# Moving the compression-weight setup on the tensor and vector engines into the dense feed-forward loop, and trimming clock-keeping matmuls

A Trainium2 kernel in raw Bass, reviewed for correctness before it was run.

## The reference

~~~python
import jax, jax.numpy as jnp
from jax import lax
import numpy as np
D_MODEL = 1024
BATCH = 1
SEQ = 256
DEPTH = 2
DEC_BATCH = 8
DEC_SEQ = 1
PAST_LEN = 1024
PAGE_SIZE = 128
N_POOL_LAYERS = (DEPTH + 1) // 2
N_NSA_LAYERS = DEPTH // 2
POOL_WINDOWS = (2, 4, 8, 16)
N_POOL_GROUPS = len(POOL_WINDOWS)
POOL_GROUP = D_MODEL // N_POOL_GROUPS
POOL_BUF = max(POOL_WINDOWS) - 1
N_HEADS = 16
HEAD_DIM = D_MODEL // N_HEADS
N_KV_HEADS = 4
GQA = N_HEADS // N_KV_HEADS
CMP_BLOCK = 32
SLC_BLOCK = 64
SLC_TOPK = 16
WINDOW = 512
Q_BLOCK = 64
N_BRANCH = 3
KV_W = N_KV_HEADS * HEAD_DIM
Q_W = N_HEADS * HEAD_DIM
NSA_IN_COLS = Q_W + 6 * KV_W + N_BRANCH * N_HEADS
FORCE_BONUS = 1000.0
D_FF = 3584
N_EXPERTS = 8
TOP_K = 2
EPS = 1e-6
NEG = -1e30
kernel_name = 'pool_nsa_hybrid_decode_step'
def rmsnorm(x, g):
    xf = x.astype(jnp.float32)
    y = xf * lax.rsqrt(jnp.mean(xf * xf, axis=-1, keepdims=True) + EPS)
    return (y * g.astype(jnp.float32)).astype(x.dtype)
def alibi_slopes():
    h = jnp.arange(1, N_HEADS + 1, dtype=jnp.float32)
    return jnp.exp2(-8.0 * h / N_HEADS).reshape(N_KV_HEADS, GQA)
def masked_softmax(s, mask, axes):
    s = jnp.where(mask, s, NEG)
    m = jnp.max(s, axis=axes, keepdims=True)
    p = jnp.where(mask, jnp.exp(s - m), 0.0)
    return p / jnp.maximum(jnp.sum(p, axis=axes, keepdims=True), 1e-30)
def pool_mix(h, buf, w_pool, pool_scale):
    B, Q, D = h.shape
    P = buf.shape[1]
    full = jnp.concatenate([buf, h], axis=1)
    c = jnp.pad(jnp.cumsum(full.astype(jnp.float32), axis=1), ((0, 0), (1, 0), (0, 0)))
    end = P + 1 + jnp.arange(Q)
    c_end = c[:, end]
    parts = []
    for g, w in enumerate(POOL_WINDOWS):
        sl = slice(g * POOL_GROUP, (g + 1) * POOL_GROUP)
        start = jnp.maximum(end - w, 0)
        cnt = (end - start).astype(jnp.float32)[None, :, None]
        parts.append((c_end[..., sl] - c[:, start, sl]) / cnt)
    pooled = (jnp.concatenate(parts, axis=-1) - h.astype(jnp.float32)).astype(h.dtype)
    mixed = jnp.einsum('bqgc,gce->bqge', pooled.reshape(B, Q, N_POOL_GROUPS, POOL_GROUP), w_pool)
    y = mixed.reshape(B, Q, D) * pool_scale
    return y, full[:, -POOL_BUF:]
def nsa_project(h, w_in):
    B, L, _ = h.shape
    z = h @ w_in
    q = z[..., :Q_W].reshape(B, L, N_KV_HEADS, GQA, HEAD_DIM)
    kv = z[..., Q_W:Q_W + 6 * KV_W].reshape(B, L, 6, N_KV_HEADS, HEAD_DIM)
    gates = jax.nn.sigmoid(z[..., Q_W + 6 * KV_W:].astype(jnp.float32)).reshape(B, L, N_BRANCH, N_KV_HEADS, GQA)
    return q, kv, gates
def compress(x, w_cmp):
    B, L = x.shape[:2]
    nc = L // CMP_BLOCK
    xb = x[:, :nc * CMP_BLOCK].reshape(B, nc, CMP_BLOCK, N_KV_HEADS, HEAD_DIM)
    return jnp.einsum('bnckd,ck->bnkd', xb, w_cmp)
def to_slc_blocks(x):
    B, L = x.shape[:2]
    ns = -(-L // SLC_BLOCK)
    x = jnp.pad(x, ((0, 0), (0, ns * SLC_BLOCK - L), (0, 0), (0, 0)))
    return x.reshape(B, ns, SLC_BLOCK, N_KV_HEADS, HEAD_DIM).transpose(0, 3, 1, 2, 4)
def nsa_attend(q, gates, q_pos, kc, vc, ks, vs, kw, vw, w_pos):
    f32 = jnp.float32
    scale = HEAD_DIM ** -0.5
    slopes = alibi_slopes()
    tq = q_pos.astype(f32)
    B, Q = q.shape[:2]
    nc = kc.shape[1]
    c_idx = jnp.arange(nc)
    c_end = (c_idx + 1) * CMP_BLOCK - 1
    c_mid = c_idx.astype(f32) * CMP_BLOCK + (CMP_BLOCK - 1) / 2
    s_c = jnp.einsum('bqkgd,bckd->bkgqc', q, kc, preferred_element_type=f32) * scale \
        - slopes[:, :, None, None] * (tq[:, None] - c_mid[None, :])
    p_c = masked_softmax(s_c, c_end[None, :] <= q_pos[:, None], -1)
    o_c = jnp.einsum('bkgqc,bckd->bqkgd', p_c, vc)
    ns = ks.shape[2]
    r = SLC_BLOCK // CMP_BLOCK
    imp = jnp.pad(p_c.sum(axis=2), ((0, 0), (0, 0), (0, 0), (0, ns * r - nc)))
    imp = imp.reshape(B, N_KV_HEADS, Q, ns, r).sum(-1)
    blk = q_pos // SLC_BLOCK
    j = jnp.arange(ns)[None, :]
    valid = j <= blk[:, None]
    forced = (j == 0) | (j == blk[:, None]) | (j == blk[:, None] - 1)
    score = jnp.where(valid, imp + jnp.where(forced, FORCE_BONUS, 0.0), -1.0)
    _, idx = lax.top_k(score, min(SLC_TOPK, ns))
    gather = jax.vmap(jax.vmap(lambda blocks, ids: blocks[ids]))
    gk = gather(ks, idx)
    gv = gather(vs, idx)
    pos = idx[..., None] * SLC_BLOCK + jnp.arange(SLC_BLOCK)
    dist = (tq[:, None, None] - pos.astype(f32))[:, :, None]
    s_s = jnp.einsum('bqkgd,bkqnsd->bkgqns', q, gk, preferred_element_type=f32) * scale \
        - slopes[:, :, None, None, None] * dist
    mask_s = (pos <= q_pos[:, None, None])[:, :, None]
    p_s = masked_softmax(s_s, mask_s, (-2, -1))
    o_s = jnp.einsum('bkgqns,bkqnsd->bqkgd', p_s, gv)
    wp = w_pos[None, :]
    tp = q_pos[:, None]
    s_w = jnp.einsum('bqkgd,bwkd->bkgqw', q, kw, preferred_element_type=f32) * scale \
        - slopes[:, :, None, None] * (tq[:, None] - w_pos.astype(f32)[None, :])
    mask_w = (wp <= tp) & (tp - wp < WINDOW) & (wp >= 0)
    p_w = masked_softmax(s_w, mask_w, -1)
    o_w = jnp.einsum('bkgqw,bwkd->bqkgd', p_w, vw)
    o = gates[:, :, 0, :, :, None] * o_c + gates[:, :, 1, :, :, None] * o_s + gates[:, :, 2, :, :, None] * o_w
    return o.astype(q.dtype)
def nsa_prompt(h, w_in, w_cmp_k, w_cmp_v, w_o):
    B, L, _ = h.shape
    q, kv, gates = nsa_project(h, w_in)
    kc = compress(kv[:, :, 0], w_cmp_k)
    vc = compress(kv[:, :, 1], w_cmp_v)
    ks = to_slc_blocks(kv[:, :, 2])
    vs = to_slc_blocks(kv[:, :, 3])
    kwp = jnp.pad(kv[:, :, 4:6], ((0, 0), (WINDOW, 0), (0, 0), (0, 0), (0, 0)))
    nqb = L // Q_BLOCK
    qb = q.reshape(B, nqb, Q_BLOCK, N_KV_HEADS, GQA, HEAD_DIM).transpose(1, 0, 2, 3, 4, 5)
    gb = gates.reshape(B, nqb, Q_BLOCK, N_BRANCH, N_KV_HEADS, GQA).transpose(1, 0, 2, 3, 4, 5)
    def one_block(args):
        qi, gi, i = args
        t0 = i * Q_BLOCK
        q_pos = t0 + jnp.arange(Q_BLOCK)
        band = lax.dynamic_slice_in_dim(kwp, t0, WINDOW + Q_BLOCK, axis=1)
        w_pos = t0 - WINDOW + jnp.arange(WINDOW + Q_BLOCK)
        return nsa_attend(qi, gi, q_pos, kc, vc, ks, vs, band[:, :, 0], band[:, :, 1], w_pos)
    o = lax.map(one_block, (qb, gb, jnp.arange(nqb)))
    o = o.transpose(1, 0, 2, 3, 4, 5).reshape(B, L, Q_W)
    wb = min(WINDOW, L)
    return o @ w_o, kv[:, :, :4], kv[:, L - wb:, 4:6]
def nsa_sample(h, past, win_buf, w_in, w_cmp_k, w_cmp_v, w_o):
    B, Q, _ = h.shape
    q, kv, gates = nsa_project(h, w_in)
    P = past.shape[1]
    full = jnp.concatenate([past, kv[:, :, :4]], axis=1)
    kc = compress(full[:, :, 0], w_cmp_k)
    vc = compress(full[:, :, 1], w_cmp_v)
    ks = to_slc_blocks(full[:, :, 2])
    vs = to_slc_blocks(full[:, :, 3])
    wb = win_buf.shape[1]
    win = jnp.concatenate([win_buf, kv[:, :, 4:6]], axis=1)
    w_pos = P - wb + jnp.arange(wb + Q)
    q_pos = P + jnp.arange(Q)
    o = nsa_attend(q, gates, q_pos, kc, vc, ks, vs, win[:, :, 0], win[:, :, 1], w_pos)
    keep = min(WINDOW, wb + Q)
    return o.reshape(B, Q, Q_W) @ w_o, kv[:, :, :4], win[:, wb + Q - keep:]
def swiglu(h, wg, wu, wd):
    return (jax.nn.silu(h @ wg) * (h @ wu)) @ wd
def moe(h, w_router, wg, wu, wd):
    logits = (h @ w_router).astype(jnp.float32)
    top_v, top_i = lax.top_k(logits, TOP_K)
    wts = jax.nn.softmax(top_v, axis=-1)
    gate = jnp.sum(jax.nn.one_hot(top_i, N_EXPERTS, dtype=jnp.float32) * wts[..., None], axis=-2)
    acc = jnp.zeros(h.shape, jnp.float32)
    for e in range(N_EXPERTS):
        acc = acc + gate[..., e, None] * swiglu(h, wg[e], wu[e], wd[e])
    return acc.astype(h.dtype)
def setup_inputs(seed: int = 0) -> dict:
    key = jax.random.key(seed)
    k = jax.random.split(key, 24)
    f32 = jnp.float32
    n_pages = PAST_LEN // PAGE_SIZE
    n_used = DEC_BATCH * n_pages
    n_phys = n_used + n_used // 4
    win_buf = min(WINDOW, PAST_LEN)
    def nrm(kk, shape, s):
        return jax.random.normal(kk, shape, f32) * s
    page_table = jax.random.permutation(k[5], n_phys)[:n_used].astype(jnp.int32).reshape(DEC_BATCH, n_pages)
    return {
        'x_prompt': nrm(k[0], (BATCH, SEQ, D_MODEL), 1.0),
        'x_sample': nrm(k[1], (DEC_BATCH, DEC_SEQ, D_MODEL), 1.0),
        'state_pool': nrm(k[2], (N_POOL_LAYERS, DEC_BATCH, POOL_BUF, D_MODEL), 1.0),
        'cache_kv': nrm(k[3], (N_NSA_LAYERS, n_phys, PAGE_SIZE, 4, N_KV_HEADS, HEAD_DIM), 1.0),
        'state_win': nrm(k[4], (N_NSA_LAYERS, DEC_BATCH, win_buf, 2, N_KV_HEADS, HEAD_DIM), 1.0),
        'page_table': page_table,
        'norm_mix': 1.0 + nrm(k[6], (DEPTH, D_MODEL), 0.05),
        'w_pool': nrm(k[7], (N_POOL_LAYERS, N_POOL_GROUPS, POOL_GROUP, POOL_GROUP), POOL_GROUP ** -0.5),
        'pool_scale': 0.5 + nrm(k[8], (N_POOL_LAYERS, D_MODEL), 0.05),
        'w_nsa_in': nrm(k[9], (N_NSA_LAYERS, D_MODEL, NSA_IN_COLS), D_MODEL ** -0.5),
        'w_cmp_k': (1.0 + nrm(k[10], (N_NSA_LAYERS, CMP_BLOCK, N_KV_HEADS), 0.1)) / CMP_BLOCK,
        'w_cmp_v': (1.0 + nrm(k[11], (N_NSA_LAYERS, CMP_BLOCK, N_KV_HEADS), 0.1)) / CMP_BLOCK,
        'w_nsa_out': nrm(k[12], (N_NSA_LAYERS, Q_W, D_MODEL), Q_W ** -0.5),
        'norm_ffn': 1.0 + nrm(k[13], (DEPTH, D_MODEL), 0.05),
        'w_ffn_gate': nrm(k[14], (N_POOL_LAYERS, D_MODEL, D_FF), D_MODEL ** -0.5),
        'w_ffn_up': nrm(k[15], (N_POOL_LAYERS, D_MODEL, D_FF), D_MODEL ** -0.5),
        'w_ffn_down': nrm(k[16], (N_POOL_LAYERS, D_FF, D_MODEL), D_FF ** -0.5),
        'w_router': nrm(k[17], (N_NSA_LAYERS, D_MODEL, N_EXPERTS), D_MODEL ** -0.5),
        'w_moe_gate': nrm(k[18], (N_NSA_LAYERS, N_EXPERTS, D_MODEL, D_FF), D_MODEL ** -0.5),
        'w_moe_up': nrm(k[19], (N_NSA_LAYERS, N_EXPERTS, D_MODEL, D_FF), D_MODEL ** -0.5),
        'w_moe_down': nrm(k[20], (N_NSA_LAYERS, N_EXPERTS, D_FF, D_MODEL), D_FF ** -0.5),
        'norm_final': 1.0 + nrm(k[21], (D_MODEL,), 0.05),
    }
def reference(x_prompt, x_sample, state_pool, cache_kv, state_win, page_table,
              norm_mix, w_pool, pool_scale, w_nsa_in, w_cmp_k, w_cmp_v, w_nsa_out,
              norm_ffn, w_ffn_gate, w_ffn_up, w_ffn_down,
              w_router, w_moe_gate, w_moe_up, w_moe_down, norm_final):
    xp, xs = x_prompt, x_sample
    pool_p, pool_s, kv_p, kv_s, win_p, win_s = [], [], [], [], [], []
    for i in range(DEPTH):
        j = i // 2
        hp = rmsnorm(xp, norm_mix[i])
        hs = rmsnorm(xs, norm_mix[i])
        if i % 2 == 0:
            yp, sp = pool_mix(hp, hp[:, :0], w_pool[j], pool_scale[j])
            ys, ss = pool_mix(hs, state_pool[j], w_pool[j], pool_scale[j])
            pool_p.append(sp)
            pool_s.append(ss)
        else:
            yp, kp, wp = nsa_prompt(hp, w_nsa_in[j], w_cmp_k[j], w_cmp_v[j], w_nsa_out[j])
            past = cache_kv[j, page_table]
            past = past.reshape(page_table.shape[0], -1, 4, N_KV_HEADS, HEAD_DIM)
            ys, ksn, wsn = nsa_sample(hs, past, state_win[j], w_nsa_in[j], w_cmp_k[j], w_cmp_v[j], w_nsa_out[j])
            kv_p.append(kp)
            kv_s.append(ksn)
            win_p.append(wp)
            win_s.append(wsn)
        xp = xp + yp
        xs = xs + ys
        hp = rmsnorm(xp, norm_ffn[i])
        hs = rmsnorm(xs, norm_ffn[i])
        if i % 2 == 0:
            xp = xp + swiglu(hp, w_ffn_gate[j], w_ffn_up[j], w_ffn_down[j])
            xs = xs + swiglu(hs, w_ffn_gate[j], w_ffn_up[j], w_ffn_down[j])
        else:
            xp = xp + moe(hp, w_router[j], w_moe_gate[j], w_moe_up[j], w_moe_down[j])
            xs = xs + moe(hs, w_router[j], w_moe_gate[j], w_moe_up[j], w_moe_down[j])
    y_prompt = rmsnorm(xp, norm_final)
    y_sample = rmsnorm(xs, norm_final)
    return (y_prompt, y_sample, jnp.stack(pool_p), jnp.stack(pool_s), jnp.stack(kv_p), jnp.stack(kv_s), jnp.stack(win_p), jnp.stack(win_s))
_drawn_inputs = setup_inputs
def setup_inputs(seed=0):
    import zlib
    import numpy as np
    out = dict(_drawn_inputs(seed))
    spreads = {}
    factors = {'w_cmp_k': 8.0, 'w_cmp_v': 6.163}
    for name, (base, spread) in spreads.items():
        noise = np.random.default_rng([zlib.crc32(name.encode()), seed]).standard_normal(out[name].shape)
        drawn = base * np.exp(spread * noise) if base else spread * noise
        out[name] = __import__('jax').numpy.asarray(drawn.astype(out[name].dtype))
    for name, factor in factors.items():
        out[name] = (out[name] * factor).astype(out[name].dtype)
    return out
~~~

## The kernel before

This version passed the check below.

Parts that the change does not touch are left out, as marked.

~~~python
from contextlib import ExitStack
import numpy as np
import concourse.bass as bass
from concourse import mybir
F32 = mybir.dt.float32
I32 = mybir.dt.int32
ALU = mybir.AluOpType
ACT = mybir.ActivationFunctionType
AX = mybir.AxisListType.X
P = 128
D = 1024
NC = D // P
TP = 256
TS = 8
T = TP + TS
EPS = 1e-6
NEG = -1e30
POOL_WINDOWS = (2, 4, 8, 16)
POOL_BUF = 15
NH, NKV, GQA, HD = 16, 4, 4, 64
KVW = NKV * HD
QW = NH * HD
PAST = 1024
PAGE = 128
NPAGE = PAST // PAGE
CMP = 32
NCMP_P = TP // CMP
NCMP_D = PAST // CMP
SLC = 64
NSLC_D = PAST // SLC
WIN = 512
FORCE = 1000.0
SCALE = HD ** -0.5
DFF = 3584
NE = 8
FG = 512
NG = DFF // FG
FS = FG // P
NSLOT = 7
TILE = NC * FG
CAP = T // 3
NTC = 3
MAXI = NE + 8
EXPERT_TILES = 3 * NG
USES_BEFORE = 4
SLOPES = np.exp2(-8.0 * np.arange(1, NH + 1, dtype=np.float32) / NH).astype(np.float32)
# ... lines 47 to 91 left out
class Steps:
# ... lines 93 to 104 left out
    def end(self):
        assert self.n - self.start == self.per, (self.n - self.start, self.per)
        self.it = None
def bc(ap, axis, n):
    shape = list(ap.shape)
    shape.insert(axis, n)
    return ap.unsqueeze(axis).to_broadcast(shape)
def build(nc, x_prompt, x_sample, state_pool, cache_kv, state_win, page_table, norm_mix, w_pool, pool_scale,
# ... lines 113 to 117 left out
    with ctx:
        def sb(name, shape, dt=F32):
            return ctx.enter_context(nc.sbuf_tensor(name, shape, dt))
        def sem(name):
            return ctx.enter_context(nc.semaphore(name))
# ... lines 123 to 145 left out
        wkT = sb("wkT", [P, 2, 2, CMP])
        wb = sb("wb", [P, 2, NKV, 4])
        AR = 15800
        arena = sb("arena", [P, AR])
        banks = ctx.enter_context(nc.psum_tensor("banks", [P, 8, 512], F32))
# ... lines 151 to 179 left out
        KC_, VC_, KS_, VS_, KW_, VW_ = range(6)
# ... lines 181 to 195 left out
        KT = kt_f.rearrange("p (s t) -> p s t", s=2)
# ... lines 197 to 200 left out
        PR = PR_f.rearrange("p (s r t) -> p s r t", s=4, r=2)
        PT = PT_f.rearrange("p (s t) -> p s t", s=3)
        pst = pst_f.rearrange("p (s n r) -> p s n r", s=4, n=4)
        NEG_MAX, SUM, INV_SUM, WEIGHT = range(4)
# ... lines 205 to 224 left out
        eps = sb("eps", [P, 1])
        consts_in, vecs_in, xin, xsin, states_in, wpool_in, router_in, wgates_in, wcmp_in, pages_in = (
            sem(n) for n in ("consts_in", "vecs_in", "xin", "xsin", "states_in", "wpool_in", "router_in", "wgates_in",
                             "wcmp_in", "pages_in"))
        tile_in = [sem(f"tile_in{s}") for s in range(NSLOT)]
        kb_in = [sem(f"kb_in{i}") for i in range(3)]
        stored, rows_moved, kw_in = sem("stored"), sem("rows_moved"), sem("kw_in")
        xt_ps, xt_act, xt_dve, st_ps, st_sb, vec_ps, vec_sb, wkT_ps, wkT_sb, wb_ready = (
            sem(n) for n in ("xt_ps", "xt_act", "xt_dve", "st_ps", "st_sb", "vec_ps", "vec_sb", "wkT_ps", "wkT_sb",
                             "wb_ready"))
        sq_ready, ms_ready, rms_ready, h_ready = (sem(n) for n in ("sq_ready", "ms_ready", "rms_ready", "h_ready"))
        po_ps, po_sb, pooled, mixed, pool_added = (sem(n) for n in ("po_ps", "po_sb", "pooled", "mixed", "pool_added"))
        gu_ps, silu_done, hid_done, down_ps, ffn_added = (sem(n) for n in (
            "gu_ps", "silu_done", "hid_done", "down_ps", "ffn_added"))
# ... lines 239 to 265 left out
        N_PROJ = 21
        UNITS = 6 * TS
# ... lines 268 to 286 left out
        GCOL = QW + 6 * KVW
# ... lines 288 to 408 left out
        def _(gp):
            for s, w in enumerate((w_cmp_k, w_cmp_v)):
                for q in range(4):
                    gp.dma_start(wn[CMP * q:CMP * (q + 1), s, :], w[0]).then_inc(wcmp_in, 16)
            with nc.allow_non_contiguous_dma(reason="256 numbers"):
                for s, w in enumerate((w_cmp_k, w_cmp_v)):
                    gp.dma_start(wcT[:, s, :], w[0].rearrange("c k -> k c")).then_inc(wcmp_in, 16)
            gp.dma_start(new_pool_sample[0, :, 0:POOL_BUF - 1], state_pool[0, :, 1:POOL_BUF]).then_inc(stored, 16)
            gp.wait_ge(po_sb, 2)
# ... lines 418 to 437 left out
        def _(pe):
            def norm_sums(k):
                for c in range(NC):
                    pe.wait_ge(sq_ready, NC * k + c + 1)
                    last = mm(banks[:, 0, 0:T], ones, sq[:, c], start=(c == 0), stop=(c == NC - 1))
                last.then_inc(ms_ready, 1)
            def h_chunk(k, c):
                pe.wait_ge(h_ready, NC * k + c + 1)
            def keep_clock(n, bank):
                for _ in range(n):
                    mm(banks[:, bank, :], ones, cst[:, 0:512], start=True, stop=True)
            pe.wait_ge(ident_in, 16)
            pe.wait_ge(xin, 16)
            pe.wait_ge(xsin, 16)
            for c in range(NC):
                for j in range(2):
                    tr(banks[:, c, j * P:(j + 1) * P], x_nat[:, j, c * P:(c + 1) * P], ident)
                tr(banks[:, c, TP:T], xs_nat[0:TS, c * P:(c + 1) * P], ident[0:TS, 0:TS]).then_inc(xt_ps, 1)
            pe.wait_ge(vecs_in, 6 * 16)
            pe.wait_ge(xt_dve, 3)
            tr(banks[:, 2, 0:48], vec_rows[:, :], ident[0:48, 0:48]).then_inc(vec_ps, 1)
            norm_sums(0)
            n_state = TS * POOL_BUF
            pe.wait_ge(states_in, 16)
            for c in range(NC):
                last = tr(banks[:, 1 + 2 * (c // 4), (c % 4) * n_state:(c % 4 + 1) * n_state],
                          st_nat[0:n_state, c * P:(c + 1) * P], ident[0:n_state, 0:n_state])
                if c % 4 == 3:
                    last.then_inc(st_ps, 1)
            pe.wait_ge(xt_dve, 4)
            for c in range(NC):
                h_chunk(0, c)
                last = tr(banks[0:POOL_BUF + TS, 5 + c // 4, (c % 4) * P:(c % 4 + 1) * P],
                          hT[:, c, TP - POOL_BUF:T], ident)
                if c % 4 == 3:
                    last.then_inc(po_ps, 1)
            pe.wait_ge(consts_in, 16)
            keep_clock(4, 7)
            pe.wait_ge(wpool_in, 4 * 16)
            pe.wait_ge(st_sb, 2)
            pe.wait_ge(vec_sb, 1)
            pe.wait_ge(xt_dve, 3)
            pe.wait_ge(po_sb, 2)
            for g in range(4):
                pe.wait_ge(pooled, g + 1)
                for e in range(2):
                    for c in range(2):
                        last = mm(banks[:, 2 * g + e, 0:T], wpool[:, g, c, e * P:(e + 1) * P], pl[:, 2 * g + c],
                                  start=(c == 0), stop=(c == 1))
                    last.then_inc(mixed, 1)
            norm_sums(1)
            pe.wait_ge(wcmp_in, 10 * 16)
            pe.wait_ge(pool_added, 5)
            for a in range(2):
                last = mm(banks[:, 4, 64 * a:64 * (a + 1)], K("k_rows", NKV)[:, P * a:P * (a + 1)],
                          wcT[:, :, :].rearrange("k s c -> k (s c)"), start=True, stop=True)
            last.then_inc(wkT_ps, 1)
            keep_clock(5, 7)
            def dense_up(g):
                for s in range(FS):
                    u = FS * g + s
                    if u >= 2:
                        pe.wait_ge(hid_done, u - 1)
                    for kind in range(2):
                        t = 3 * g + kind
                        if s == 0:
                            wait_tile(pe, t)
                        w = slot_view(t % NSLOT, "up")
                        for c in range(NC):
                            if u == 0 and kind == 0:
                                h_chunk(1, c)
                            last = mm(banks[:, 2 * kind + u % 2, 0:T], w[:, c, s * P:(s + 1) * P], hT[:, c],
                                      start=(c == 0), stop=(c == NC - 1))
                    last.then_inc(gu_ps, 1)
            def dense_down(g):
                if g == 0:
                    pe.wait_ge(wkT_sb, 1)
                t = 3 * g + 2
                wait_tile(pe, t)
                pe.wait_ge(hid_done, FS * (g + 1))
                w = slot_view(t % NSLOT, "down")
                for d in range(NC):
                    u = NC * g + d
                    if u >= 4:
                        pe.wait_ge(ffn_added, u - 3)
                    for s in range(FS):
                        last = mm(banks[:, 4 + u % 4, 0:T], w[:, s, d * P:(d + 1) * P], hid[:, g % 2, s],
                                  start=(s == 0), stop=(s == FS - 1))
                    last.then_inc(down_ps, 1)
            for g in range(NG + 1):
                if g < NG:
                    dense_up(g)
                if g:
                    dense_down(g - 1)
            norm_sums(2)
            keep_clock(3, 7)
            for n in range(N_PROJ):
                if n >= 4:
                    pe.wait_ge(proj_dve if n % 2 else proj_act, (n - 4) // 2 + 1)
                if n in (12, 16):
                    pe.wait_ge(wq_ready, 2 * ((n - 12) // 4 + 1))
                if n == N_PROJ - 1:
                    pe.wait_ge(wgates_in, 16)
                    w, rows = w_gates[:, :, :], 48
                else:
                    t = KV_TILE0 + n // 4
                    if n % 4 == 0 and n < 12:
                        wait_tile(pe, t)
                    w, rows = slot_view(t % NSLOT, "up"), P
                for c in range(NC):
                    if n == 0:
                        h_chunk(2, c)
                    if n == N_PROJ - 1:
                        lhs = w[:, c, :]
                    elif n < 12:
                        lhs = w[:, c, (n % 4) * P:(n % 4 + 1) * P]
                    else:
                        at = c * FG + (n - 12) % GQA * P
                        lhs = wq[(n - 12) // GQA][:, at:at + P]
                    last = mm(banks[0:rows, n % 4, 0:T], lhs, hT[:, c], start=(c == 0), stop=(c == NC - 1))
                last.then_inc(proj_ps, 1)
            pe.wait_ge(cp_ready, 3)
            for a in range(2):
                last = tr(banks[0:NCMP_P, 7, P * a:P * (a + 1)], vcp[:, a, :], ident)
            last.then_inc(vcp_ps, 1)
            pe.wait_ge(proj_act, 6)
            pe.wait_ge(proj_dve, 6)
            for w in range(9):
                j, quad = divmod(w, 3)
                rows = P if j < 2 else TS
                if w == 3:
                    pe.wait_ge(vcp_sb, 1)
                if w >= 4:
                    pe.wait_ge(nat_dve if w % 2 else nat_act, (w - 4) // 2 + 1)
                for c in range(4):
                    last = tr(banks[0:rows, 4 + w % 4, c * P:(c + 1) * P], zkv[:, 4 * quad + c, j * P:j * P + rows],
                              ident)
                last.then_inc(nat_ps, 1)
            pe.wait_ge(proj_act, 11)
            pe.wait_ge(nat_dve, 3)
            for j in range(3):
# ... lines 579 to 582 left out
            pe.wait_ge(proj_dve, 10)
            mm(banks[:, 2, 0:KVW], K("blk_of", NCMP_P), vcn_p[0:NCMP_P, :], start=True, stop=True).then_inc(rep_ps, 1)
            pe.wait_ge(qz_ready, 1)
            pe.wait_ge(wb_ready, 1)
            for r, kind in enumerate((KS_, KW_)):
                for a in range(2):
                    mm(banks[:, 3, TS * r:TS * (r + 1)], qa[:, a], zkv[:, 2 * kind + a, TP:T],
                       start=(r == 0 and a == 0), stop=(a == 1), skip_group_check=True)
            pe.wait_ge(nat_act, 5)
            pe.wait_ge(gate_e, 1)
            def key_unit(n):
# ... lines 594 to 609 left out
                last.then_inc(kt_ps, 1)
            def prompt_compressed(quarter):
                a = quarter // 2
                if quarter == 0:
                    pe.wait_ge(kc_sb, 2)
                for g in range(2 * (quarter % 2), 2 * (quarter % 2) + 2):
                    for i in range(2):
                        at = ((a * GQA + g) * 2 + i) * 2 * NCMP_P
                        last = mm(banks[:, 7, at:at + 2 * NCMP_P], qT[:, a, g, i * P:(i + 1) * P],
                                  kcz[:, a].rearrange("p k n -> p (k n)"), start=True, stop=True)
                if quarter == 3:
                    last.then_inc(cs_ps, 1)
            def unit_scores(n):
# ... lines 623 to 625 left out
                if n == 4:
                    pe.wait_ge(vcz_ready, 2)
                mm(banks[:, bank, :], qz[:, a, b], KT[:, n % 2], start=(b == 0 and a == 0),
                   stop=(b == TS - 1 and a == 1), skip_group_check=True).then_inc(sc_done, 1)
            def compress_half(m, s):
                b, hf = divmod(m, 2)
# ... lines 632 to 636 left out
                for pg in range(4):
                    for a in range(2):
                        at = ((s * NPAGE + 4 * hf + pg) * 2 + a) * 8
                        last = mm(banks[:, 6 + b % 2, at:at + 8], v[:, pg, s * KVW + P * a:s * KVW + P * (a + 1)],
                                  wb[:, s, 2 * a:2 * a + 2, :], start=True, stop=True)
                if s == 1:
                    last.then_inc(comp_ps, 1)
            def compressed_scores(b):
                pe.wait_ge(kc_sb, b + 1)
                for a in range(2):
                    last = mm(banks[:, 3, 32:32 + NCMP_D], qz[:, a, b], kcT[:, b % 2, a],
                              start=False, stop=(b == TS - 1 and a == 1), skip_group_check=True)
                last.then_inc(kc_used, 1)
            pe.wait_ge(nat_act, 4)
            pe.wait_ge(nat_dve, 4)
            keep_clock(3, 0)
            for n in range(UNITS):
                key_unit(n)
# ... lines 655 to 669 left out
            pe.wait_ge(gates_ready, 1)
            mm(banks[:, 6, 64:112], K("spread_b", TS), gn[0:TS, 2, :], start=True, stop=True).then_inc(gd_ps, 1)
            pe.wait_ge(dec_read, 1)
            for b in range(TS):
# ... lines 674 to 678 left out
            pe.wait_ge(imp_in, 1)
            mm(banks[:, 6, 0:NSLC_D], K("same_kv"), sm16[:, 0:NSLC_D], start=True, stop=True).then_inc(imp_ps, 1)
            def where(n):
                m, r = divmod(n, 4)
# ... lines 683 to 685 left out
            def prompt_scores(n):
# ... lines 687 to 689 left out
                for r, kind in enumerate((KS_, KW_)):
                    last = mm(banks[:, 4 + n % 2, 256 * r:256 * r + P * (i + 1)], qT[half, a, g, i * P:(i + 1) * P],
                              zkv[half, 2 * kind + a, 0:P * (i + 1)], start=True, stop=True)
                last.then_inc(ps_ps, 1)
            def prompt_transposes(n):
# ... lines 695 to 703 left out
            def prompt_values(n):
                m, a, g, k2, i, half = where(n)
                if n % 4 == 0:
                    if m >= 2:
                        pe.wait_ge(o_sb, m - 1)
                    mm(banks[:, m % 2, 0:TP], vcz[:, m], pcT, start=True, stop=False, skip_group_check=True)
                pe.wait_ge(pt_sb, n + 1)
                for r, kind in enumerate((VS_, VW_)):
                    for t in range(i + 1):
                        at = (r * (i + 1) + t) * P
                        c0 = kind * KVW + (2 * a + k2) * HD
                        last = mm(banks[half, m % 2, i * P:(i + 1) * P], kvn[:, t, c0:c0 + HD],
                                  PT[:, n % 3, at:at + P], start=False, stop=(r == 1 and t == i),
                                  skip_group_check=True)
                last.then_inc(pv_done, 1)
            def decode_values(b, quarter):
                n = 2 * TS + b
                if quarter == 0:
                    pe.wait_ge(kb_in[n % 3], kb_value(n))
                    if b >= 2:
                        pe.wait_ge(od_sb, b - 1)
                hs = slice(NH * b, NH * (b + 1))
                out = banks[0:NH, 6 + b % 2, 0:KVW]
                if quarter == 0:
                    for r, kind in enumerate((VS_, VW_)):
                        mm(out, PnT[0:TS, r, hs], kvs[0:TS, kind * KVW:(kind + 1) * KVW], start=(r == 0), stop=False)
                    mm(out, PcT[0:NCMP_D, hs], vcn[0:NCMP_D, b, :], start=False, stop=False)
                for c in range(3 * quarter, 3 * quarter + 3):
                    prob = PsT[:, c, hs] if c < 8 else PwT[:, c - 8, hs]
                    last = mm(out, prob, kbuf[n % 3][:, c * KVW:(c + 1) * KVW], start=False, stop=(c == 11))
                if quarter == 3:
                    last.then_inc(od_ps, 1)
            def decode_outputs(b):
# ... lines 737 to 742 left out
            for n in range(36):
                if n < 32:
                    prompt_scores(n)
                if n == 1:
                    keep_clock(7, 7)
                    pe.wait_ge(vcn_sb, 4)
                    pe.wait_ge(dprob, 1)
# ... lines 750 to 773 left out
            for c in range(NC):
                if c >= 4:
                    pe.wait_ge(wo_added, c - 3)
                for m in range(8):
                    a, g = divmod(m, GQA)
                    last = mm(banks[:, 4 + c % 4, 0:T],
                              slot_view((O_TILE0 + a) % NSLOT, "down")[:, g, c * P:(c + 1) * P], hT[:, m],
                              start=(m == 0), stop=(m == 7))
                last.then_inc(wo_ps, 1)
            norm_sums(3)
            pe.wait_ge(wo_added, 7)
            keep_clock(5, 6)
            for c in range(NC):
                h_chunk(3, c)
            pe.wait_ge(router_in, 16)
            for j in range(NTC):
                for c in range(NC):
                    last = mm(banks[0:CAP, 6, NE * j:NE * (j + 1)], hT[:, c, j * CAP:(j + 1) * CAP], router[:, c, :],
                              start=(c == 0), stop=(c == NC - 1))
            last.then_inc(lg_ps, 1)
            for w in range(6):
# ... lines 795 to 797 left out
                last.then_inc(xn_ps, 1)
            keep_clock(2, 7)
            pe.wait_ge(sel_ready, 1)
            for j in range(NTC):
                for q in range(j + 1):
                    mm(banks[0:CAP, 6, 32 + NE * j:32 + NE * (j + 1)],
                       K("before", CAP) if q == j else ones[0:CAP, 0:CAP], sel[0:CAP, q], start=(q == 0), stop=(q == j))
            for q in range(NTC):
                last = mm(banks[:, 6, 64:64 + NE], ones[0:CAP, :], sel[0:CAP, q], start=(q == 0), stop=(q == NTC - 1))
            last.then_inc(pos_ps, 1)
            def gather():
                for c in range(NC):
                    for j in range(NTC):
                        last = mm(banks[:, 6 + c // 4, (c % 4) * CAP:(c % 4 + 1) * CAP],
                                  xn[0:CAP, j, c * P:(c + 1) * P], Pm[0:CAP, j, :], start=(j == 0), stop=(j == NTC - 1))
                last.then_inc(xe_ps, 1)
            keep_clock(4, 7)
            pe.wait_ge(xn_act, 3)
            pe.wait_ge(xn_dve, 3)
# ... lines 817 to 819 left out
            gather()
            keep_clock(1, 2)
            def expert_up(i, g):
                if g == 0:
# ... lines 824 to 828 left out
                for kind in range(2):
                    wait_expert_tile(pe, i, 3 * g + kind)
                    w = slot_view((3 * g + kind) % NSLOT, "up")
                    for s in range(FS):
                        for c in range(NC):
                            last = mm(banks[:, 2 * kind + g % 2, s * CAP:(s + 1) * CAP], w[:, c, s * P:(s + 1) * P],
                                      xe[:, c], start=(c == 0), stop=(c == NC - 1))
                last.then_inc(mgu_ps, 1)
            def expert_down(i, g):
# ... lines 838 to 840 left out
                for hf in range(2):
                    for s in range(FS):
                        last = mm(banks[0:CAP, 4 + hf, :], mh[:, g % 2, s], w[:, s, 512 * hf:512 * (hf + 1)],
                                  start=(g == 0 and s == 0), stop=(g == NG - 1 and s == FS - 1))
                last.then_inc(mdn_ps, 1)
            OUT_BANKS = (6, 7, 1, 3)
            with pe.Fori(0, count) as i:
# ... lines 848 to 861 left out
                for c in range(NC):
                    if c >= 4:
                        pe.wait_ge(so_added, i * NC + (NC + c - 3))
                    mm(banks[:, OUT_BANKS[c % 4], 0:T], ynat[0:CAP, c * P:(c + 1) * P], GT[0:CAP, :],
                       start=True, stop=True).then_inc(so_ps, 1)
            norm_sums(4)
            keep_clock(6, 7)
            for w in (0, 2, 4, 1, 3, 5):
                j, hf = divmod(w, 2)
# ... lines 871 to 877 left out
        def _(act):
# ... lines 879 to 896 left out
            for hf in range(2):
                act.wait_ge(po_ps, hf + 1)
                nc.scalar.copy(pool_out[0:POOL_BUF + TS, 512 * hf:512 * (hf + 1)],
                               banks[0:POOL_BUF + TS, 5 + hf, :]).then_inc(po_sb, 1)
            norm(1, pool_added)
            for u in range(FS * NG):
                act.wait_ge(gu_ps, u + 1)
# ... lines 904 to 1000 left out
        def _(dve):
            V = nc.vector
            tt, ts, stt, red = V.tensor_tensor, V.tensor_scalar, V.scalar_tensor_tensor, V.tensor_reduce
            step = Steps(dve, dve_steps)
            def norm(k, v):
                dve.wait_ge(rms_ready, k + 1)
                step(V.reciprocal(rstd[:, :], rms[:, :]))
                step.settle()
                for c in range(NC):
                    stt(hT[:, c], xT[:, c], vecT[:, v, c:c + 1], rstd[:, :], ALU.mult, ALU.mult).then_inc(h_ready, 1)
            V.memset(eps[:, :], EPS).then_inc(eps_ready, 1)
            for c in range(0, NC, 2):
                dve.wait_ge(xt_ps, c + 1)
                V.tensor_copy(xT[:, c], banks[:, c, 0:T]).then_inc(xt_dve, 1)
            dve.wait_ge(vec_ps, 1)
            V.tensor_copy(vecT[:, :, :].rearrange("p v c -> p (v c)"), banks[:, 2, 0:48]).then_inc(vec_sb, 1)
            dve.wait_ge(vec_sb, 1)
            dve.wait_ge(xt_dve, 4)
            dve.wait_ge(xt_act, 4)
            norm(0, V_MIX0)
            dve.wait_ge(h_ready, NC)
            dve.wait_ge(ms_ready, 1)
            dve.wait_ge(consts_in, 16)
            h = hT[:, :, 0:TP]
            for src, dst, shift in ((h, s2, 1), (s2[:, 2:8], s4, 2), (s4[:, 2:6], s8, 4), (s8[:, 2:4], s16, 8)):
                step(tt(dst[:, :, shift:], src[:, :, shift:], src[:, :, 0:TP - shift], ALU.add))
                step(V.tensor_copy(dst[:, :, 0:shift], src[:, :, 0:shift]))
                step.settle()
            dve.wait_ge(st_sb, 2)
            for g, (s, w) in enumerate(zip((s2, s4[:, 0:2], s8[:, 0:2], s16), POOL_WINDOWS)):
                cs = slice(2 * g, 2 * g + 2)
                s = s[:, 0:2]
                step(stt(pl[:, cs, 0:TP], s, 1.0 / w, h[:, cs], ALU.mult, ALU.subtract))
                e = edge_f[:, 0:2 * (w - 1)].rearrange("p (c t) -> p c t", c=2)
                step(tt(e, s[:, :, 0:w - 1], bc(K("inv_cnt")[:, 0:w - 1], 1, 2), ALU.mult))
                step(red(ssum, stT[:, cs, :, 16 - w:], AX, ALU.add))
                step.settle()
                step(tt(pl[:, cs, 0:w - 1], e, h[:, cs, 0:w - 1], ALU.subtract))
                step(tt(ssum, ssum, hT[:, cs, TP:T], ALU.add))
                step.settle()
                stt(pl[:, cs, TP:T], ssum, 1.0 / w, hT[:, cs, TP:T], ALU.mult, ALU.subtract).then_inc(pooled, 1)
                dve.wait_ge(pooled, g + 1)
            for c in range(NC):
                dve.wait_ge(mixed, c + 1)
                stt(xT[:, c], banks[:, c, 0:T], vecT[:, V_POOL, c:c + 1], xT[:, c], ALU.mult, ALU.add
                    ).then_inc(pool_added, 1)
            dve.wait_ge(pool_added, NC)
            dve.wait_ge(po_ps, 2)
            norm(1, V_FFN0)
            dve.wait_ge(wkT_ps, 1)
            V.tensor_copy(wkT[:, :, :, :].rearrange("p a s c -> p (a s c)"), banks[:, 4, 0:128]).then_inc(wkT_sb, 1)
            tt(wb[:, :, :, :].rearrange("p s k n -> p (s k) n"),
               bc(wn[:, :, :].rearrange("p s k -> p (s k)"), 2, 4), bc(K("quarter"), 1, 8), ALU.mult).then_inc(wb_ready, 1)
            def dense_adds(g):
                for d in range(NC):
                    u = NC * g + d
                    dve.wait_ge(down_ps, u + 1)
                    if g:
                        dve.wait_ge(ffn_added, u - NC + 1)
                    tt(xT[:, d], banks[:, 4 + u % 4, 0:T], xT[:, d], ALU.add).then_inc(ffn_added, 1)
            for g in range(NG + 1):
                if g < NG:
                    for s in range(FS):
                        u = FS * g + s
                        dve.wait_ge(silu_done, u + 1)
                        if g >= 2 and s == 0:
                            dve.wait_ge(down_ps, NC * (g - 1))
                        tt(hid[:, g % 2, s], sg[:, u % 2], banks[:, 2 + u % 2, 0:T], ALU.mult).then_inc(hid_done, 1)
                if g:
                    dense_adds(g - 1)
            dve.wait_ge(ffn_added, NC * NG)
            norm(2, V_MIX1)
            def order_queries(q):
                wait_tile(dve, Q_TILE0 + q)
                src = slot_view(Q_SLOT0 + q, "up").rearrange("p c (k g d) -> p c k g d", k=2, g=GQA)
                dst = wq[q].rearrange("p (c g k d) -> p c g k d", c=NC, g=GQA, k=2)
                if q:
                    dve.wait_ge(wq_ready, 2)
                for k2 in range(2):
                    V.tensor_copy(dst[:, :, :, k2, :], src[:, :, k2]).then_inc(wq_ready, 1)
            dve.wait_ge(qz_zero, 3)
            def compress_prompt():
                dve.wait_ge(proj_act, 2)
                dve.wait_ge(proj_dve, 2)
                for s, kind in enumerate((KC_, VC_)):
                    for a in range(2):
                        at = (2 * s + a) * TP
                        step(tt(sc_s[:, at:at + TP].rearrange("p (n c) -> p n c", n=NCMP_P),
                                zkv[:, 2 * kind + a, 0:TP].rearrange("p (n c) -> p n c", n=NCMP_P),
                                bc(wkT[:, a, s, :], 1, NCMP_P), ALU.mult))
                step.settle()
                red(vcp, sc_s[:, 2 * TP:4 * TP].rearrange("p (a n c) -> p a n c", a=2, n=NCMP_P), AX, ALU.add
                    ).then_inc(cp_ready, 1)
                for k2 in range(2):
                    half = slice(HD * k2, HD * (k2 + 1))
                    red(kcz[half, :, k2], sc_s[half, 0:2 * TP].rearrange("p (a n c) -> p a n c", a=2, n=NCMP_P), AX,
                        ALU.add).then_inc(cp_ready, 1)
            order_queries(0)
            for n in range(1, N_PROJ, 2):
                if n == 7:
                    order_queries(1)
                if n == 13:
                    compress_prompt()
                dve.wait_ge(proj_ps, n + 1)
                if n < 12:
                    V.tensor_copy(zkv[:, n], banks[:, n % 4, 0:T]).then_inc(proj_dve, 1)
                else:
# ... lines 1108 to 1119 left out
            for a in range(2):
                for k2 in range(2):
# ... lines 1122 to 1124 left out
                    step(V.tensor_copy(dst, qT[HD * k2:HD * (k2 + 1), a, :, TP:T].rearrange("p g b -> p b g")))
                    own = qa[HD * k2:HD * (k2 + 1), a].rearrange("p (b k g) -> p b k g", b=TS, k=NKV)[:, :, 2 * a + k2]
                    last = V.tensor_copy(own, qT[HD * k2:HD * (k2 + 1), a, :, TP:T].rearrange("p g b -> p b g"))
            last.then_inc(qz_ready, 1)
# ... lines 1129 to 1135 left out
            def compressed_softmax():
# ... lines 1137 to 1145 left out
                step.settle()
                tt(pc3, pc3, bc(spread[:, 0:32], 2, NCMP_P), ALU.subtract).then_inc(cs_in, 1)
            def repeat_values():
                dve.wait_ge(rep_ps, 1)
                for a in range(2):
                    src = bc(banks[:, 2, P * a:P * (a + 1)].rearrange("p (k d) -> p k d", k=2), 1, GQA)
                    mask = bc(K("head_of")[:, 8 * a:8 * (a + 1)].rearrange("p (g k) -> p g k", g=GQA), 3, HD)
                    tt(vcz[:, 4 * a:4 * (a + 1)].rearrange("p g (k d) -> p g k d", k=2), src, mask, ALU.mult
                       ).then_inc(vcz_ready, 1)
            def compressed_weights():
                dve.wait_ge(cs_exp, 1)
                for i in range(2):
                    step(tt(pcp[:, i], pcp[:, i], bc(K("cmp_mask")[:, 8 * i:8 * (i + 1)], 1, NH), ALU.mult))
                step.settle()
                step(red(spread[:, 0:32], pc3, AX, ALU.add))
# ... lines 1161 to 1167 left out
                step.settle()
                tt(pc3, pc3, bc(spread[:, 0:32], 2, NCMP_P), ALU.mult).then_inc(cs_w, 1)
            for n in range(1, UNITS, 2):
                dve.wait_ge(kt_ps, n + 1)
# ... lines 1172 to 1198 left out
            def prompt_max(n):
# ... lines 1200 to 1202 left out
                if n >= 4:
                    dve.wait_ge(pt_ps, n - 3)
                stt(PR[:, n % 4, :, 0:width], bc(K("dist_p")[:, TP - width:TP], 1, 2), float(SLOPES[hd]),
                    banks[:, 4 + n % 2, :].rearrange("p (r t) -> p r t", r=2)[:, :, 0:width], ALU.mult, ALU.add
                    ).then_inc(ps_in, 1)
                dve.wait_ge(ps_in, n + 1)
                red(pst[:, n % 4, NEG_MAX], PR[:, n % 4, :, 0:width], AX, ALU.max, negate=True).then_inc(ps_max, 1)
            dve.wait_ge(sc_done, UNITS)
            dve.wait_ge(kc_used, TS)
# ... lines 1212 to 1217 left out
            step(V.memset(sc_w[:, 0:1], NEG))
            step(tt(pn[:, :, :], banks[:, 3, 0:2 * TS].rearrange("p (r b) -> p r b", r=2), bc(K("is_b"), 1, 2),
                    ALU.mult))
            step.settle()
# ... lines 1222 to 1224 left out
            dve.wait_ge(dec_read, 1)
            red(sm[:, 0:1], sc_c, AX, ALU.max, negate=True).then_inc(dec_max, 1)
            dve.wait_ge(gd_ps, 1)
            step(tt(gd, banks[:, 6, 64:112].rearrange("p (r h) -> p r h", r=3), bc(K("is_head"), 1, 3), ALU.mult))
            step.settle()
            step(red(gdec, gd, AX, ALU.add))
# ... lines 1231 to 1249 left out
            s3 = sc_s[:, 0:PAST].rearrange("p (j t) -> p j t", t=SLC)
            step(tt(s3, s3, bc(sm16[:, 48:64], 2, SLC), ALU.add))
            step.settle()
            step(red(sm[:, 1:2], sc_s, AX, ALU.max, negate=True))
            red(sm[:, 2:3], sc_w, AX, ALU.max, negate=True).then_inc(dec_max, 1)
            prompt_max(0)
            prompt_max(1)
# ... lines 1257 to 1267 left out
            def prompt_weights(n):
# ... lines 1269 to 1276 left out
                step.settle()
                tt(PR[:, o, :, 0:width], PR[:, o, :, 0:width], bc(pst[:, o, WEIGHT], 2, width), ALU.mult
                   ).then_inc(pw_ready, 1)
            for n in range(37):
# ... lines 1281 to 1302 left out
            R = slice(0, CAP)
# ... lines 1304 to 1307 left out
            step.settle()
            order3 = bc(K("e_order", CAP), 1, NTC)
            for r, (src, oh) in enumerate(((lg, oh1), (l2, oh2))):
                m = top[:, 3 * r:3 * r + 3]
                step(red(m, src[R], AX, ALU.max))
                step.settle()
                step(tt(eq[R], src[R], bc(m, 2, NE), ALU.is_equal))
                step.settle()
                step(tt(eq[R], eq[R], order3, ALU.mult))
                step.settle()
                step(red(top[:, 9:12], eq[R], AX, ALU.max))
                step.settle()
                step(tt(oh[R], eq[R], bc(top[:, 9:12], 2, NE), ALU.is_equal))
                step.settle()
                if r == 0:
# ... lines 1323 to 1336 left out
            step(tt(top[:, 18:21], top[:, 15:18], top[:, 6:9], ALU.mult))
            step(tt(oh1[R], oh1[R], bc(top[:, 15:18], 2, NE), ALU.mult))
            step.settle()
            step(tt(oh2[R], oh2[R], bc(top[:, 18:21], 2, NE), ALU.mult))
            step.settle()
            for r in range(3):
# ... lines 1343 to 1402 left out
INPUTS = ["x_prompt", "x_sample", "state_pool", "cache_kv", "state_win", "page_table", "norm_mix", "w_pool",
          "pool_scale", "w_nsa_in", "w_cmp_k", "w_cmp_v", "w_nsa_out", "norm_ffn", "w_ffn_gate", "w_ffn_up",
          "w_ffn_down", "w_router", "w_moe_gate", "w_moe_up", "w_moe_down", "norm_final"]
OUTPUTS = [(1, TP, D), (TS, 1, D), (1, 1, POOL_BUF, D), (1, TS, POOL_BUF, D), (1, 1, TP, 4, NKV, HD),
           (1, TS, 1, 4, NKV, HD), (1, 1, TP, 2, NKV, HD), (1, TS, WIN, 2, NKV, HD)]
def kernel(**inputs):
# ... lines 1409 to 1412 left out
    for name in INPUTS:
        a = np.ascontiguousarray(inputs[name])
        arrays["in_" + name] = a
        args.append(nc.dram_tensor("in_" + name, a.shape, mybir.dt.from_np(a.dtype), kind="ExternalInput").ap())
    table = np.concatenate(list(constants().values()), axis=1)
    arrays["in_consts"] = table
    args.append(nc.dram_tensor("in_consts", table.shape, F32, kind="ExternalInput").ap())
    for i, shape in enumerate(OUTPUTS):
        args.append(nc.dram_tensor(f"out_{i}", shape, F32, kind="ExternalOutput").ap())
# ... lines 1422 to 1425 left out
~~~

## The change

The two small matmuls that spread the compression weights over partitions, and the vector work that evacuates them and builds `wb`, sat between the second norm and the first feed-forward matmul. The change moves them behind the first feed-forward group, where the weights are still early enough for their consumers. The tensor engine can then start the dense matmuls as soon as `hT` is ready. The filler matmuls that keep the clock up are cut from five to three after `norm_sums(1)` and dropped after `norm_sums(2)`.

~~~diff
--- before.py
+++ after.py
@@ -485,15 +485,9 @@
                         last = mm(banks[:, 2 * g + e, 0:T], wpool[:, g, c, e * P:(e + 1) * P], pl[:, 2 * g + c],
                                   start=(c == 0), stop=(c == 1))
                     last.then_inc(mixed, 1)
             norm_sums(1)
-            pe.wait_ge(wcmp_in, 10 * 16)
-            pe.wait_ge(pool_added, 5)
-            for a in range(2):
-                last = mm(banks[:, 4, 64 * a:64 * (a + 1)], K("k_rows", NKV)[:, P * a:P * (a + 1)],
-                          wcT[:, :, :].rearrange("k s c -> k (s c)"), start=True, stop=True)
-            last.then_inc(wkT_ps, 1)
-            keep_clock(5, 7)
+            keep_clock(3, 7)
             def dense_up(g):
                 for s in range(FS):
                     u = FS * g + s
                     if u >= 2:
@@ -526,12 +520,18 @@
                     last.then_inc(down_ps, 1)
             for g in range(NG + 1):
                 if g < NG:
                     dense_up(g)
+                if g == 0:
+                    pe.wait_ge(wcmp_in, 10 * 16)
+                    pe.wait_ge(pool_added, 5)
+                    for a in range(2):
+                        last = mm(banks[:, 4, 64 * a:64 * (a + 1)], K("k_rows", NKV)[:, P * a:P * (a + 1)],
+                                  wcT[:, :, :].rearrange("k s c -> k (s c)"), start=True, stop=True)
+                    last.then_inc(wkT_ps, 1)
                 if g:
                     dense_down(g - 1)
             norm_sums(2)
-            keep_clock(3, 7)
             for n in range(N_PROJ):
                 if n >= 4:
                     pe.wait_ge(proj_dve if n % 2 else proj_act, (n - 4) // 2 + 1)
                 if n in (12, 16):
@@ -1046,20 +1046,21 @@
                     ).then_inc(pool_added, 1)
             dve.wait_ge(pool_added, NC)
             dve.wait_ge(po_ps, 2)
             norm(1, V_FFN0)
-            dve.wait_ge(wkT_ps, 1)
-            V.tensor_copy(wkT[:, :, :, :].rearrange("p a s c -> p (a s c)"), banks[:, 4, 0:128]).then_inc(wkT_sb, 1)
-            tt(wb[:, :, :, :].rearrange("p s k n -> p (s k) n"),
-               bc(wn[:, :, :].rearrange("p s k -> p (s k)"), 2, 4), bc(K("quarter"), 1, 8), ALU.mult).then_inc(wb_ready, 1)
             def dense_adds(g):
                 for d in range(NC):
                     u = NC * g + d
                     dve.wait_ge(down_ps, u + 1)
                     if g:
                         dve.wait_ge(ffn_added, u - NC + 1)
                     tt(xT[:, d], banks[:, 4 + u % 4, 0:T], xT[:, d], ALU.add).then_inc(ffn_added, 1)
             for g in range(NG + 1):
+                if g == 1:
+                    dve.wait_ge(wkT_ps, 1)
+                    V.tensor_copy(wkT[:, :, :, :].rearrange("p a s c -> p (a s c)"), banks[:, 4, 0:128]).then_inc(wkT_sb, 1)
+                    tt(wb[:, :, :, :].rearrange("p s k n -> p (s k) n"),
+                       bc(wn[:, :, :].rearrange("p s k -> p (s k)"), 2, 4), bc(K("quarter"), 1, 8), ALU.mult).then_inc(wb_ready, 1)
                 if g < NG:
                     for s in range(FS):
                         u = FS * g + s
                         dve.wait_ge(silu_done, u + 1)
~~~

## The check

The check is the build for the chip, then a run in the instruction-level simulator with its race detector on. The run must end, and the outputs must be finite and agree with the reference within bounds. The ways it can end:

A. it passes
B. a data race: two accesses to the same memory (SBUF, PSUM or DRAM) that nothing orders, a PSUM bank conflict among them
C. a semaphore race: a wait that different increments can meet, or an increment or clear that is not ordered with a wait and can change what the wait sees
D. deadlock or hang: instructions wait on each other for ever, whether the build finds the cycle, the simulator stops, or the run times out
E. NaN or inf turns up in an output or on the way
F. wrong values: finite, but they differ from the reference by more than the check allows
G. a read of memory that was never written or still holds another tile's data, or an access out of bounds
H. the build refuses the kernel: no space, an operand or instruction that the hardware rules do not allow, or a check of the builder such as low-precision accumulation
I. the chip stops the program with an error

## The review, before the run

**Wait cycle between PE and DVE (highest risk).**
- PE now runs `dense_up(0)`, the two wkT matmuls, `dense_up(1)`, then `dense_down(0)`.
- `dense_up(0)` covers u = 0..3 and waits at most for `hid_done` 2. DVE delivers `hid_done` 1..4 in its g = 0 trip, which no longer contains a wait on `wkT_ps`.
- PE then waits `wcmp_in` 160. The gpsimd queue starts exactly 8 + 2 = 10 such DMAs before its first visible wait. `pool_added` 5 is long met, since DVE reaches 8 before `norm(1, V_FFN0)`.
- DVE's g = 1 trip waits `wkT_ps` 1, copies, increments `wkT_sb`, builds `wb`, then makes hid units 4..7.
- `dense_up(1)` waits for `hid_done` 3, 4, 5 and 6. Values 5 and 6 come after the DVE copy, whose only new requirement is a PE instruction issued before `dense_up(1)`.
- `dense_down(0)` waits `wkT_sb` 1 and `hid_done` 4, both already on their way. There is no cycle.

**PSUM bank 4.**
- Its earlier contents are the mixed output of chunk 4, read by DVE before `pool_added` 5, and the wait moved along with the matmuls.
- `dense_up` uses banks `2 * kind + u % 2`, so 0..3 only. DVE's copy of bank 4 can overlap `dense_up(1)` without sharing a bank.
- The next writer of bank 4 is `dense_down(0)` at u = 0, behind `pe.wait_ge(wkT_sb, 1)`. The write, read, rewrite chain is complete.
- The two `start=True` matmuls use disjoint columns and neither accumulates. By the Trainium skill's PSUM page, the second start clears bits and not data, so the first result survives.

**PSUM bank 7.**
- `keep_clock(3, 7)` follows `norm_sums(1)`, which waits `sq_ready` up to 16. ACT's `norm(1, pool_added)` must follow `pool_added` 8 before squaring chunk 7, so DVE has finished reading bank 7. The old five-matmul call relied on the same chain, because `pool_added` 5 did not cover bank 7.
- After `norm_sums(2)` the filler is gone. The next visible write to bank 7 is the `vcp` transpose behind `cp_ready` 3. DVE raises that after its last `ffn_added` read.
- Nothing visible consumes filler values. Bank 7 was also fully written earlier by `keep_clock(4, 7)`, so no unwritten read appears.

**PSUM bank 0.** The first projection follows `norm_sums(2)` more closely, but n = 0 waits `h_chunk(2, c)`. That lies behind `rms_ready`, and so behind ACT's read of bank 0.

**SBUF operands living longer.** `wn` and `wcT` must now survive through the first feed-forward group. Their allocation is not shown, and some buffers share `arena`. They are written as `wn[:, :, :].rearrange` and `wcT[:, :, :].rearrange`, the same form as the standalone `wkT` and `wb`. Arena views such as `vcp` are passed bare. An overlap with `sg` or `hid` is therefore unlikely. This is the place that deserves the least trust.

**Orderings that the old placement gave for free.**
- DVE's early hid writes no longer follow `wkT_ps`. They still follow `silu_done`, then `gu_ps`, then all earlier PE work, including the reads of `pl` and `sq`.
- DVE's read of `wn` still follows `wcmp_in` through PE and `wkT_ps`.
- `compress_prompt` reads `wkT` on the same engine that wrote it. The skill's VectorE page says the pipeline drain alone does not make that safe. Here `wkT_sb` passes through PE's `dense_down(0)` and returns through `down_ps` and `proj_act`.
- PE reads `wb` behind `wb_ready` 1.

**Counts and names.** `wkT_ps`, `wkT_sb` and `wb_ready` are each incremented once, since the `g == 0` and `g == 1` blocks run once each. None of the moved instructions goes through `step`, so the `Steps` total is unchanged. The new loop variable `a` and `last` clash with nothing read later.

**Numerics and shapes.** The moved instructions are the same, with the same operands and dtypes.

Chances: A 94%, B 2%, C 0.5%, D 1%, E 0.5%, F 1%, G 0.5%, H 0.3%, I 0.2%.

Forecast: A

## The result

The version passed the check.

## Which parts matter

Each of these was run through the same check:

- the change without its part at lines 489 to 495 (from `pe.wait_ge(wcmp_in, 10 * 16)`) of the kernel before: failed with a data race ("PsumBankConflict: PSUM bank conflict (core 0): DVE READ(banks) and the earlier PE WRITE(banks) both use PSUM bank 4, partitions 0-31, and nothing orders them: the earlier instruction is PE instruction #150 and engine DVE is only synchronized with PE instructions through #148. Two engines may not access one 2048-byte PSUM bank within the same 32-partition quadrant at the same time, reads included and whether or not their bytes overlap (here partitions 0-127 on PE and 0-127 on DVE): the bank is one single-ported RAM per partition and the hardware does not ")
- the change without its part at lines 530 to 530 (from `if g:`) of the kernel before: deadlocked ("DeadlockException: Deadlock detected! / simulate(): machine quiescent with 52 timeline(s) still parked — deadlock: /   core 0 I-2425: parked on SemWait { wait: SyncWait { sync_type: semaphore, id: 151, ant_name: Some("nat_act"), wait_mode: sem_ge_imm, wait_value: Some(5), wait_reg: None }, receive_overhead_ns: 8 }")
- the change without its part at lines 1050 to 1053 (from `dve.wait_ge(wkT_ps, 1)`) of the kernel before: deadlocked ("DeadlockException: Deadlock detected! / simulate(): machine quiescent with 52 timeline(s) still parked — deadlock: /   core 0 I-2425: parked on SemWait { wait: SyncWait { sync_type: semaphore, id: 151, ant_name: Some("nat_act"), wait_mode: sem_ge_imm, wait_value: Some(5), wait_reg: None }, receive_overhead_ns: 8 }")

## Why

The change moves both ends of one PE-to-DVE handshake by the same distance: past the first feed-forward group. That matching keeps it live, and its `wkT_ps` and `wkT_sb` waits keep it ordered.

**No cycle.** PE order is `dense_up(0)`, the wkT pair, `dense_up(1)`, `dense_down(0)`. In `dense_up(0)`, `pe.wait_ge(hid_done, u - 1)` asks for 1 at u = 2 and 2 at u = 3. DVE's g = 0 trip makes `hid_done` 1 to 4 and holds no wait on `wkT_ps`. DVE then reaches `dve.wait_ge(wkT_ps, 1)` at g = 1, by which point PE needs nothing more from DVE to issue the pair. `dense_up(1)` asks for `hid_done` 3 to 6, and 5 and 6 follow a DVE copy whose wait is already served.

Two runs show how narrow this is.
- With the old DVE block also left before the loop, the run deadlocks. In PE order the u = 2 wait stands before the pair. In DVE order the `wkT_ps` wait stands before the first `hid` product. PE therefore waits for `hid_done` 1 from DVE, while DVE waits for `wkT_ps` 1 from PE.
- Without the PE block after `dense_up`, nothing raises `wkT_ps`. DVE stops at g = 1 after `hid_done` 4, and PE stops at u = 6, which asks for 5.

Both messages name a wait on `nat_act` for 5. By code order that is a downstream waiter, one of 52 parked timelines, and not the cause.

**Bank 4.** The pair writes it, `wkT_ps` releases DVE's copy, and `pe.wait_ge(wkT_sb, 1)` holds `dense_down(0)`, which writes bank 4 next at u = 0. In between, `dense_up(1)` uses only banks 0 to 3. The run that kept the old PE block as well failed here. It issues the pair twice, the first pair already satisfies `wkT_ps` 1, and DVE's later read has nothing ordering it against the second pair. The tool reports that conflict on bank 4. The threshold of 1 is right only because one pair exists.

**Banks 0 to 3.** `pe.wait_ge(pool_added, 5)` used to stand before `dense_up(0)`. What guards these banks now is `h_chunk(1, c)`, which stood there in the version before as well. DVE raises those `h_ready` counts only after `dve.wait_ge(pool_added, NC)`, when all eight mixed outputs have been read.

**Bank 7.** `keep_clock(3, 7)` has no direct wait on DVE's read of mixed chunk 7. It follows `norm_sums(1)`, which waits for `sq_ready` 16. That this implies `pool_added` 8 depends on ACT's `norm`, whose body is left out. The clean run supports it.

**Counts.** The ten gpsimd loads give `wcmp_in` 160. `wkT_ps`, `wkT_sb` and `wb_ready` each rise once, and none of the moved instructions uses `step`.

**Not settled.** Omitting the new DVE block alone, or restoring the filler after `norm_sums(2)` alone, was not run. By the code, the first would leave `dense_down(0)` waiting for `wkT_sb`. Nothing shown says whether the new version is faster.

## On a chip

The pass leaves timing open: the Trainium skill's TensorE page says the PE clock halves after an idle window of about 3.4 µs, and no run shown measures what fewer `keep_clock` matmuls do to it. The page gives this as a matter of speed, and no code shown uses the filler's results. No chip run is shown.

## The review in hindsight

The forecast of A was right. The step that decided it was to place the `wkT_ps` wait inside DVE's trips: "DVE delivers `hid_done` 1..4 in its g = 0 trip, which no longer contains a wait on `wkT_ps`". The run that left the old DVE block in place deadlocked, as that reasoning implies. The bank 4 chain was also the right second suspicion, and the run with the pair issued twice raced on that bank.

There is one real gap. The review followed the moved `pool_added` 5 wait to bank 4 and checked bank 7, but did not say what now protects banks 0 to 3 from `dense_up(0)` overwriting mixed outputs. The answer was in `h_chunk(1, c)` and `dve.wait_ge(pool_added, NC)`. The same two lines make the moved `pool_added` wait redundant where it now stands.

The bank 7 argument states what ACT's `norm` must do although its body is left out. The result agrees with it, but the printed code does not prove it.

## What to carry to other kernels

When a producer and its consumer are moved between two engines' loops, write out both instruction orders and check that each wait's supplier stands before any instruction that needs the waiter. Moving the producer while the consumer's wait also stayed in its old place deadlocked here. When a block is moved, also look for the old copy: a duplicate producer satisfies a threshold of 1 early and can leave the second write unordered. For every wait that moves away, ask what now guards each bank it used to cover. A deadlock message may name a downstream waiter, so trace back to the first unserved wait.
